# A change to a kernel

A Trainium2 kernel in Tile for eight cores. Each change is traced through the code before it is run; then its result is given, and at the end why.

## The inputs

From the reference program:

~~~python
D_MODEL = 1024
BATCH = 1
SEQ = 1024
DEPTH = 1
GDN_HEADS = 4
GDN_HEAD_DIM = 128
GDN_WIDTH = GDN_HEADS * GDN_HEAD_DIM
GDN_CONV = 4
GDN_CHUNK = 64
NSA_Q_HEADS = 8
NSA_KV_HEADS = 2
NSA_HEAD_DIM = 64
NSA_WIDTH = NSA_Q_HEADS * NSA_HEAD_DIM
NSA_KV_WIDTH = NSA_KV_HEADS * NSA_HEAD_DIM
NSA_CMP_LEN = 32
NSA_CMP_STRIDE = 16
NSA_CMP_HIDDEN = 256
NSA_SEL_LEN = 64
NSA_TOPN = 16
NSA_WINDOW = 512
NSA_QBLOCK = 64
NSA_FORCE_SCORE = 1e4
NEG_INF = -1e30
MIX_WIDTH = GDN_WIDTH + NSA_WIDTH
IN_SIZES = (GDN_WIDTH, GDN_WIDTH, GDN_WIDTH, GDN_WIDTH, GDN_HEADS, GDN_HEADS,
            NSA_WIDTH, NSA_KV_WIDTH, NSA_KV_WIDTH, NSA_KV_WIDTH, NSA_KV_WIDTH,
            NSA_KV_WIDTH, NSA_KV_WIDTH, 3 * NSA_Q_HEADS)
IN_WIDTH = 4 * GDN_WIDTH + 2 * GDN_HEADS + NSA_WIDTH + 6 * NSA_KV_WIDTH + 3 * NSA_Q_HEADS
D_FF = 2816
LN_EPS = 1e-5
RMS_EPS = 1e-6
L2_EPS = 1e-6
DN_ALPHA = (2 * DEPTH) ** 0.25
DN_BETA = (8 * DEPTH) ** -0.25
~~~

The reference program's inputs, by name, type and shape, before any split over the cores:

~~~text
x: bfloat16 [1, 1024, 1024]
ln1_g: bfloat16 [1, 1024]
ln1_b: bfloat16 [1, 1024]
ffn1_wg: bfloat16 [1, 1024, 2816]
ffn1_wu: bfloat16 [1, 1024, 2816]
ffn1_wd: bfloat16 [1, 2816, 1024]
w_in: bfloat16 [1, 1024, 3360]
gdn_conv_w: bfloat16 [1, 4, 1536]
gdn_a_log: bfloat16 [1, 4]
gdn_dt_bias: bfloat16 [1, 4]
gdn_norm_w: bfloat16 [1, 128]
nsa_cmp_pos_k: bfloat16 [1, 32, 64]
nsa_cmp_pos_v: bfloat16 [1, 32, 64]
nsa_cmp_k_w1: bfloat16 [1, 2048, 256]
nsa_cmp_k_w2: bfloat16 [1, 256, 64]
nsa_cmp_v_w1: bfloat16 [1, 2048, 256]
nsa_cmp_v_w2: bfloat16 [1, 256, 64]
w_out: bfloat16 [1, 1024, 1024]
ln2_g: bfloat16 [1, 1024]
ln2_b: bfloat16 [1, 1024]
ffn2_wg: bfloat16 [1, 1024, 2816]
ffn2_wu: bfloat16 [1, 1024, 2816]
ffn2_wd: bfloat16 [1, 2816, 1024]
ln3_g: bfloat16 [1, 1024]
ln3_b: bfloat16 [1, 1024]
~~~

## The kernel

This version passes the check below. Parts that the changes do not touch are left out, as marked.

~~~python
import numpy as np
import concourse.bass as bass
from concourse import mybir
from concourse.libnrt import PhysicalAddress, get_dma_mask_from_physical, logical_to_physical_core_id
from concourse.kernels.custom_comms.operand import DstId, remote_transfer
BF = mybir.dt.bfloat16
F32 = mybir.dt.float32
ACT = mybir.ActivationFunctionType
ALU = mybir.AluOpType
AX = mybir.AxisListType
NEG = -1e30
ALPHA = 2.0 ** 0.25
G8 = [list(range(8))]
G2 = [[0, 1], [2, 3], [4, 5], [6, 7]]
def input_shard_spec():
    return {
        "x": (None, ("core_a", "core_b"), None),
        "ffn1_wg": (None, None, "hbm"),
        "ffn1_wu": (None, None, "hbm"),
        "ffn1_wd": (None, "hbm", None),
        "ffn2_wg": (None, None, "hbm"),
        "ffn2_wu": (None, None, "hbm"),
        "ffn2_wd": (None, "hbm", None),
    }
def _consts():
# ... lines 26 to 38 left out
    U = (i[:, None] <= i[None, :]).astype(bf)
# ... lines 40 to 56 left out
def kernel(tc, ins, outs):
# ... lines 58 to 69 left out
    with tc.manual_schedule(engines={mybir.EngineType.SP, mybir.EngineType.PE, mybir.EngineType.DVE, mybir.EngineType.Activation}), tc.sbuf_pool(name="wreg", bufs=1) as wp, tc.sbuf_pool(name="sb", bufs=1) as sb, \
# ... lines 71 to 73 left out
        def place(pool, base, phase, shape, dt, name, bufs=1):
            o = cur.get(phase, base)
            n = int(np.prod(shape[1:])) * mybir.dt.size(dt)
            n = (n + 31) // 32 * 32
            cur[phase] = o + n * bufs
            return lambda: pool.tile(list(shape), dt, name=name, tag=f"{phase}_{name}", offset=o, bufs=bufs)
        def ovt(phase, shape, dt, name):
            return place(ov, 0, f"ov{phase}", shape, dt, name)()
        def bank(name="pb", shape=(128, 512), dt=F32, tag="pb"):
            return pp.tile(list(shape), dt, name=name, tag=tag, bufs=4)
        def nbank(name="pn", shape=(128, 512), dt=F32):
            return bank(name, shape, dt, "pn")
# ... lines 86 to 88 left out
        cb = sb.tile([128, 12 * 128], BF, name="cb")
# ... lines 90 to 92 left out
        def lev(l):
            return cb[:, 128 * (5 + l):128 * (6 + l)]
        FC = [(0, 256), (256, 640), (640, 1024), (1024, 1408)]
        def load_ffn(L, behind=None, between=lambda n: None):
            wg, wu, off = [], [], 0
            for n, (a, b) in enumerate(FC):
                for lst, nm in ((wg, "wg"), (wu, "wu")):
                    t = wp.tile([128, 8, b - a], BF, name=f"{L}{nm}{n}", offset=off)
                    off += 8 * (b - a) * 2
                    dma = nc.sync.dma_start(out=t[:], in_=ins[f"{L}_{nm}"][0, :, a:b].rearrange("(k p) f -> p k f", p=128))
                    if behind is not None and len(wu) == 0 and len(wg) == 0:
                        after(dma, behind)
                    lst.append(t)
                between(n)
            wd = []
            for n, (a, b) in enumerate(((0, 6), (6, 11))):
                t = wp.tile([128, b - a, 1024], BF, name=f"{L}wd{n}", offset=off)
                off += (b - a) * 2048
                nc.sync.dma_start(out=t[:], in_=ins[f"{L}_wd"][0, a * 128:b * 128, :].rearrange("(k p) f -> p k f", p=128))
                wd.append(t)
            return wg, wu, wd
        U = sb.tile([128, 128], BF, name="U")
        mc = sb.tile([128, 64], BF, name="mc")
        mct = sb.tile([64, 128], BF, name="mct")
        cw = place(ov, 22016, "ov_cw", [4, 1536], BF, "cw")()
        lnr = rot.tile([32, 128], BF, name="lnr", bufs=1)
        pos = sb.tile([32, 2, 64], BF, name="pos")
        ga = sb.tile([128, 8], BF, name="ga")
        nw = sb.tile([128, 128], BF, name="nw")
        w2 = sb.tile([128, 2, 2, 64], BF, name="w2c")
        kall = sb.tile([128, 8, 2, 2, 128], BF, name="kall")
        vall = sb.tile([128, 8, 2, 2, 65], BF, name="vall")
        kwin = sb.tile([128, 4, 2, 128], BF, name="kwin")
        for t in (kall[64:128, :, 0], kwin[64:128]):
            nc.gpsimd.memset(t, 0.0)
        def small_loads(n):
            dma = nc.sync.dma_start
            if n == 1:
                dma(out=ga[:, 0:4], in_=ins["gdn_a_log"][0:1, :].partition_broadcast(128))
                dma(out=ga[:, 4:8], in_=ins["gdn_dt_bias"][0:1, :].partition_broadcast(128))
                dma(out=cw[:], in_=ins["gdn_conv_w"][0, :, :])
                for i, nm in enumerate(("ln1_g", "ln1_b", "ln2_g", "ln2_b")):
                    dma(out=lnr[8 * i:8 * i + 8, :], in_=ins[nm][0, :].rearrange("(k p) -> k p", p=128))
            if n == 2:
                dma(out=cb[:, 128:], in_=cb_d[:, 128:])
                dma(out=U[:], in_=U_d[:, :])
                dma(out=nw[:], in_=ins["gdn_norm_w"][0:1, :].partition_broadcast(128))
                dma(out=mc[:], in_=mc_d[bass.ds(pid_sp, 1), :, :].rearrange("o q n -> (o q) n"))
                dma(out=mct[:], in_=mct_d[bass.ds(pid_sp, 1), :, :].rearrange("o q n -> (o q) n"))
            if n == 3:
                dma(out=pos[:, 0, :], in_=ins["nsa_cmp_pos_k"][0, :, :])
                dma(out=pos[:, 1, :], in_=ins["nsa_cmp_pos_v"][0, :, :])
                for kd, s in enumerate("kv"):
                    dma(out=w2[:, kd], in_=ins[f"nsa_cmp_{s}_w2"][0, :, :].rearrange("(t r) d -> r t d", r=128))
                dma(out=kall[64:66, :, 0], in_=krow_d[bass.ds(pid_sp, 1), :, :].rearrange("o r (a c d) -> (o r) a c d", a=8, c=2))
                dma(out=kwin[64:66], in_=wrow_d[bass.ds(pid_sp, 1), :, :].rearrange("o r (a c d) -> (o r) a c d", a=4, c=2))
        W1 = load_ffn("ffn1", between=small_loads)
        R2 = 67584
        off = R2
        CH = [(2056, 2824), (2824, 3360), (1536, 2048), (512, 1024), (0, 512), (1024, 1536)]
        xown = lambda k: x1T[:, k, :]
        win = []
        for n, (a, b) in enumerate(CH):
            t = wp.tile([128, 8, b - a], BF, name=f"win{n}", offset=off)
            off += 8 * (b - a) * 2
            win.append(t)
        def load_win(n):
            a, b = CH[n]
            return nc.sync.dma_start(out=win[n][:], in_=ins["w_in"][0, :, a:b].rearrange("(k p) f -> p k f", p=128))
        def wcol(k, a, n):
            for i, (lo, hi) in enumerate(CH):
                if lo <= a and a + n <= hi:
                    return win[i][:, k, a - lo:a - lo + n]
            raise AssertionError
        lnp = {}
        def load_ln(nm):
            for s in ("g", "b"):
                t = sb.tile([128, 1024], BF, name=f"{nm}{s}", tag=f"ln{s}")
                nc.sync.dma_start(out=t[:], in_=ins[f"{nm}_{s}"][0:1, :].partition_broadcast(128))
                lnp[nm, s] = t
        def after(dma, inst):
            tc.add_manual_dep(dma.ins, inst.ins.name, mybir.DependencyInfo(mybir.DependencyClass.Sync, mybir.DependencyReason.DATA), reason="load pacing")
        wba = sb.tile([128, 8, 8], BF, name="wba")
        nc.sync.dma_start(out=wba[:], in_=ins["w_in"][0, :, 2048:2056].rearrange("(k p) f -> p k f", p=128))
        load_win(1)
        kown = sb.tile([128, 2, 2, 128], BF, name="kown")
        nc.gpsimd.memset(kown[64:128], 0.0)
        nc.gpsimd.memset(kown[64:66], 1.0)
        nc.gpsimd.memset(kown[64:65], 0.0)
        qT = sb.tile([128, 2, 4, 128], BF, name="qT")
        nc.gpsimd.memset(qT[64:128], 0.0)
        nc.gpsimd.memset(qT[64:65], 1.0)
        kcmp = sb.tile([128, 2, 64], BF, name="kcmp")
        nc.gpsimd.memset(kcmp[64:128], 0.0)
        nc.gpsimd.memset(kcmp[64:66], 1.0)
        nc.gpsimd.memset(kcmp[64:65], 0.0)
        vown = sb.tile([128, 2, 2, 65], BF, name="vown")
        nc.gpsimd.memset(vown[:, :, :, 64:65], 1.0)
        vcmp = sb.tile([64, 2, 65], BF, name="vcmp")
        nc.gpsimd.memset(vcmp[:, :, 64:65], 1.0)
        mhalf = sb.tile([128, 8], F32, name="mhalf")
        nc.gpsimd.memset(mhalf[:], -0.5)
        ones_b = sb.tile([128, 128], BF, name="ones_b")
        nc.gpsimd.memset(ones_b[:], 1.0)
        one_b = sb.tile([128, 1], BF, name="one_b")
        nc.gpsimd.memset(one_b[:], 1.0)
        nm2 = sb.tile([128, 2, 3, 4, 2], BF, name="nm2")
        nc.gpsimd.memset(nm2[:], 1.0)
        def fslice(lst, f):
            for (a, b), t in zip(FC, lst):
                if a <= f * 128 < b:
                    return t, f * 128 - a
        def ffn(W, aT, hT, yo, early, hook=lambda f0: None):
            wg, wu, wd = W
            open_ = {}
            def up(f0, lo, hi):
                nf = min(2, 11 - f0)
                if f0 not in open_:
# ... lines 211 to 216 left out
                if hi == 2:
                    pg, pu = open_.pop(f0)
                    sg = rot.tile([128, 2, 2, 128], BF, name="sg", tag="sg")
# ... lines 220 to 242 left out
            return ym
        xT = ovt(1, [128, 8, 256], BF, "xT")
        for h in range(2):
            pt = bank("pt", (128, 8, 128), BF)
            for k in range(8):
                nc.tensor.transpose(pt[:, k, :], xo[:, h, k * 128:(k + 1) * 128], ident)
            cp2 = nc.vector.tensor_copy if h == 0 else nc.scalar.copy
            cp2(out=xT[:, :, h * 128:(h + 1) * 128], in_=pt[:])
        hT1 = ovt(1, [128, 11, 256], BF, "hT1")
        yo = ovt(1, [128, 1024], BF, "yo")
        yr = ovt(1, [128, 1024], BF, "yr")
        def p2p(dst, transfers_of):
            with tc.collective(replica_groups=G8, shared_outs=[dst], sems=1, alternate_barrier_sems=True) as cc:
                recv = cc.sems[0]
                for arm in tc.SwitchCoreId([mybir.EngineType.Pool], n=128):
                    me = arm.logical % 8
                    base = arm.logical - me
                    trs = []
                    for (r, s_ap, d_ap) in transfers_of(me):
                        pd = logical_to_physical_core_id(base + r, arm.node_id_4, trn_type="TRN2")
                        m = get_dma_mask_from_physical(arm.pa.phys, pd)
                        pa = PhysicalAddress.from_phys(pd)
                        trs.append(remote_transfer(dst_ids=[DstId(rid=pa.rid, pnc=pa.pnc)], dma_engine_mask=m, remote_sem=recv.sem, src=s_ap, dst=d_ap))
                    cc.remote_dma_fused(trs)
                cc.wait_inc(recv, 16, acquire=[dst])
        ea = sb.tile([128, 4], F32, name="ea")
        xa = ovt(1, [128, 1024], F32, "xa")
        cwT = sb.tile([128, 48, 1], BF, name="cwT")
        lnT = sb.tile([128, 4, 8], F32, name="lnT")
        dg = [place(wp, 0, "r1_mid", [128, 16, 128], BF, f"dg{i}") for i in range(3)]
        def setup(f0):
            if f0 == 0:
                nc.scalar.activation(ea[:], ga[:, 0:4], ACT.Exp)
            if f0 == 2:
                nc.vector.tensor_scalar(out=xa[:], in0=xo[:, 0, :], scalar1=2.0 * ALPHA, scalar2=None, op0=ALU.mult)
            if f0 == 4:
                pcw = nbank("pcw", (128, 12, 4), BF)
                for c in range(12):
                    nc.tensor.transpose(pcw[:, c, :], cw[:, c * 128:(c + 1) * 128], ident[0:4, 0:4])
                nc.vector.tensor_scalar(out=cwT[:, :, 0], in0=pcw[:].rearrange("p a b -> p (a b)"), scalar1=0.5, scalar2=None, op0=ALU.mult)
                plr = nbank("plr", (128, 32), BF)
                nc.tensor.transpose(plr[:], lnr[:], ident[0:32, 0:32])
                nc.vector.tensor_copy(out=lnT[:].rearrange("p a b -> p (a b)"), in_=plr[:])
            i = {6: 0, 8: 1, 10: 2}.get(f0)
            if i is not None:
                dg[i] = dg[i]()
                nc.vector.tensor_tensor(out=dg[i][:], in0=ident.unsqueeze(1).broadcast_to([128, 16, 128]), in1=cwT[:, 16 * i:16 * i + 16].broadcast_to([128, 16, 128]), op=ALU.mult)
        ym = ffn(W1, lambda k, lo, hi: xT[:, k, lo * 128:hi * 128], hT1, yo, 0, setup)
        p2p(yr[:], lambda me: [(me ^ 1, yo[:], yr[:])])
        eps_of = {"ln1": 4e-5, "ln2": 1e-5, "ln3": 4e-5}
        def norm(y, halves, nm):
            st = rot.tile([128, 2, 6], F32, name="bnst", tag="bnst")
            for n in range(2):
                halves(n)
                nc.vector.bn_stats(out=st[:, n, :], in_=y[:, n * 512:(n + 1) * 512])
            mv = rot.tile([128, 2], F32, name="mv", tag="mv")
            nc.vector.bn_aggr(out=mv[:], in_=st[:])
            rs = rot.tile([128, 2], F32, name="rs", tag="rs")
            nc.vector.tensor_scalar(out=rs[:, 0:1], in0=mv[:, 1:2], scalar1=eps_of[nm], scalar2=None, op0=ALU.add)
            nc.gpsimd.tensor_tensor(out=rs[:, 0:1], in0=rs[:, 0:1], in1=mhalf[:, 0:1], op=ALU.pow)
            nc.vector.scalar_tensor_tensor(out=rs[:, 1:2], in0=mv[:, 0:1], scalar=-1.0, in1=rs[:, 0:1], op0=ALU.mult, op1=ALU.mult)
            xh = rot.tile([128, 1024], BF, name="xh", tag="xh", bufs=1)
            nc.scalar.activation(xh[:, 0:384], y[:, 0:384], ACT.Identity, scale=rs[:, 0:1], bias=rs[:, 1:2])
            nc.vector.tensor_scalar(out=xh[:, 384:1024], in0=y[:, 384:1024], scalar1=mv[:, 0:1], scalar2=rs[:, 0:1], op0=ALU.subtract, op1=ALU.mult)
            return xh
        def affine(xbf, xh, nm):
            nc.vector.tensor_tensor(out=xbf[:], in0=xh[:], in1=lnp[nm, "g"][:], op=ALU.mult)
            nc.vector.tensor_tensor(out=xbf[:], in0=xbf[:], in1=lnp[nm, "b"][:], op=ALU.add)
        def affine_T(dst, xh, i):
            pts = [bank("pt", (128, 4, 128), BF) for _ in range(2)]
            for k in (4, 0, 5, 1, 6, 2, 7, 3):
                nc.tensor.transpose(pts[k // 4][:, k % 4, :], xh[:, k * 128:(k + 1) * 128], ident)
            for k in (4, 0, 5, 1, 6, 2, 7, 3):
                g, b = lnT[:, i, k:k + 1], lnT[:, i + 1, k:k + 1]
                if k < 4:
                    nc.scalar.activation(dst(k), pts[0][:, k, :], ACT.Identity, scale=g, bias=b)
                else:
                    nc.vector.tensor_scalar(out=dst(k), in0=pts[1][:, k - 4, :], scalar1=g, scalar2=b, op0=ALU.mult, op1=ALU.add)
        y1 = ovt(1, [128, 1024], F32, "y1")
        got = nc.vector.tensor_tensor(out=xa[:], in0=xa[:], in1=yr[:], op=ALU.add)
        after(load_win(3), got)
        load_win(4)
        load_win(5)
        xh = norm(y1, lambda n: nc.vector.tensor_tensor(out=y1[:, n * 512:(n + 1) * 512], in0=ym[n][:], in1=xa[:, n * 512:(n + 1) * 512], op=ALU.add), "ln1")
        halk = ovt(2, [128, 9, 4, 3], BF, "halk")
        halo = ovt(2, [128, 10, 56], BF, "halo")
        nc.vector.memset(halk[:, 0], 0.0)
        nc.vector.memset(halo[:, 0], 0.0)
        nc.vector.memset(halo[:, 9], 0.0)
        kc2 = ovt(2, [128, 2, 3, 144], BF, "kc2")
        nc.gpsimd.memset(kc2[:], 0.0)
        x1T = sb.tile([128, 8, 128], BF, name="x1T")
        affine_T(lambda k: x1T[:, k, :], xh, 0)
        def allgather(dsts_srcs):
            with tc.collective(replica_groups=G8, shared_outs=[d for d, _ in dsts_srcs], sems=1) as cc:
                tot = 0
                for d, s in dsts_srcs:
                    tot += cc.remote_dma_broadcast_einops(d, s, remote_sem=cc.sems[0], repeat="R p f -> S p R f")
                cc.wait_inc(cc.sems[0], tot, acquire=[d for d, _ in dsts_srcs])
        raw = ovt(2, [128, 12, 131], BF, "raw")
        rkc = ovt(2, [128, 2, 144], BF, "rkc")
        hsk = sb.tile([128, 4, 3], BF, name="hsk")
        hso = sb.tile([128, 56], BF, name="hso")
        tiny = sb.tile([128, 1], F32, name="tiny")
        table = lambda f: nc.scalar.activation(tiny[:], mhalf[:, 0:1], f)
        table(ACT.Softplus)
        def project(i, tails):
            for j0 in (0, 2):
                pr = bank("pr", (128, 2, 128))
                for j in range(2):
                    for k in range(8):
                        nc.tensor.matmul(pr[:, j, :], lhsT=wcol(k, (4 * i + j0 + j) * 128, 128), rhs=xown(k), start=(k == 0), stop=(k == 7))
                c = cp[j0 // 2]
                c(tails[:, j0:j0 + 2, :], pr[:, :, 125:128])
                c(raw[:, 4 * i + j0:4 * i + j0 + 2, 3:131], pr[:])
        cp = (lambda out, in_: nc.vector.tensor_copy(out=out, in_=in_), lambda out, in_: nc.scalar.copy(out=out, in_=in_))
        tails = hso[:, 0:24].rearrange("p (k t) -> p k t", t=3)
        project(1, hsk)
        allgather([(halk[:, 1:9].rearrange("p r k t -> p r (k t)"), hsk[:].rearrange("p k t -> p (k t)"))])
        pga = bank("pga", (128, 32))
        for i, (c, n) in enumerate(((2048, 8), (3336, 24))):
            for k in range(8):
                nc.tensor.matmul(pga[:, 8 * i:8 * i + n], lhsT=xown(k), rhs=wba[:, k, :] if i == 0 else wcol(k, c, n), start=(k == 0), stop=(k == 7))
        tt = sb.tile([128, 32], F32, name="tt")
        nc.vector.tensor_scalar(out=tt[:], in0=pga[:], scalar1=-1.0, scalar2=None, op0=ALU.mult)
        nc.vector.tensor_tensor(out=tt[:, 4:8], in0=pga[:, 4:8], in1=ga[:, 4:8], op=ALU.add)
        sp = sb.tile([128, 32], F32, name="sp")
        nc.scalar.activation(sp[:], tt[:], ACT.Softplus)
        table(ACT.Tanh)
        project(0, tails[:, 0:4])
        got = nc.vector.tensor_copy(out=raw[:, 4:8, 0:3], in_=halk[:, bass.ds(pid_v, 1)].rearrange("p o k t -> p (o k) t"))
        after(load_win(0), got)
        def project_nq():
            pq = nbank("pq", (128, 4, 128))
            for j in range(4):
                for k in range(8):
                    nc.tensor.matmul(pq[:, j, :], lhsT=wcol(k, 2056 + j * 128, 128), rhs=xown(k), start=(k == 0), stop=(k == 7))
            qv = qT[0:64].rearrange("p v (j h) t -> p (v j) h t", h=2)
            for h in range(2):
                nc.scalar.mul(out=qv[:, :, h, :], in_=pq[h * 64:(h + 1) * 64], mul=0.125)
        def project_kcvc():
            pc = nbank("pc", (128, 2, 128))
            for kd, c in enumerate((2568, 2696)):
                for k in range(8):
                    nc.tensor.matmul(pc[:, kd, :], lhsT=wcol(k, c, 128), rhs=xown(k), start=(k == 0), stop=(k == 7))
            nc.vector.tensor_copy(out=hso[:, 24:56].rearrange("p (a b) -> p a b", b=16), in_=pc[:, :, 0:16])
            nc.vector.tensor_copy(out=rkc[:, :, 0:128], in_=pc[:])
            allgather([(halo[:, 1:9], hso[:])])
        def project_kv():
            pk = bank("pk", (128, 2, 128))
            for i, c in enumerate((2824, 3080)):
                for k in range(8):
                    nc.tensor.matmul(pk[:, i, :], lhsT=wcol(k, c, 128), rhs=xown(k), start=(k == 0), stop=(k == 7))
            for kv in range(2):
                nc.vector.tensor_copy(out=kown[0:64, :, kv, :], in_=pk[kv * 64:(kv + 1) * 64, :, :])
            pv = bank("pv", (128, 2, 2, 64))
            for i, c in enumerate((2952, 3208)):
                for k in range(8):
                    nc.tensor.matmul(pv[:, i].rearrange("p a b -> p (a b)"), lhsT=xown(k), rhs=wcol(k, c, 128), start=(k == 0), stop=(k == 7))
            nc.scalar.copy(out=vown[:, :, :, 0:64], in_=pv[:])
            allgather([(kall[0:64].rearrange("p r a b c -> p r (a b c)"), kown[0:64].rearrange("p a b c -> p (a b c)")),
                       (vall[:].rearrange("p r a b c -> p r (a b c)"), vown[:].rearrange("p a b c -> p (a b c)"))])
        def halos():
            prev = halo[:, bass.ds(pid_v, 1), 0:24].rearrange("p o (k t) -> p (o k) t", t=3)
            got = nc.vector.tensor_copy(out=raw[:, 0:4, 0:3], in_=prev[:, 0:4])
            nc.vector.tensor_copy(out=raw[:, 8:12, 0:3], in_=prev[:, 4:8])
            nc.vector.tensor_copy(out=rkc[:, :, 128:144], in_=halo[:, bass.ds(pid_v + 2, 1), 24:56].rearrange("p o (a b) -> p (o a) b", b=16))
            after(load_win(2), got)
        g = sb.tile([128, 4], F32, name="g")
        nc.vector.scalar_tensor_tensor(out=g[:], in0=sp[:, 4:8], scalar=-1.0, in1=ea[:], op0=ALU.mult, op1=ALU.mult)
        def split3(x, n, name):
            t = sb.tile([128, 3, n], BF, name=name)
            r = sb.tile([128, n], F32, name=name + "r")
            nc.vector.tensor_copy(out=t[:, 0], in_=x)
            for i in (1, 2):
                nc.vector.tensor_tensor(out=r[:], in0=(x if i == 1 else r[:]), in1=t[:, i - 1], op=ALU.subtract)
                nc.vector.tensor_copy(out=t[:, i], in_=r[:])
            return t
        g3 = split3(g[:], 4, "g3")
        ar = sb.tile([128, 5, 4], F32, name="ar")
        nc.vector.tensor_scalar(out=ar[:, 0], in0=sp[:, 0:4], scalar1=-1.0, scalar2=None, op0=ALU.mult)
        ngc = sb.tile([128, 4], F32, name="ngc")
        pgc = bank("pgc", (128, 2, 4))
        for r, w in enumerate((U, ones_b)):
            for i in range(3):
                nc.tensor.matmul(pgc[:, r, :], lhsT=w[:], rhs=g3[:, i], start=(i == 0), stop=(i == 2))
        nc.vector.tensor_copy(out=ar[:, 2:4], in_=pgc[:])
        nc.vector.tensor_tensor(out=ar[:, 1], in0=ar[:, 0], in1=ar[:, 2], op=ALU.add)
        nc.vector.tensor_scalar(out=ngc[:], in0=ar[:, 2], scalar1=-1.0, scalar2=None, op0=ALU.mult)
        v3 = split3(ar[:, 1:3].rearrange("p a b -> p (a b)"), 8, "v3")
        nc.vector.tensor_tensor(out=ar[:, 4], in0=ar[:, 3], in1=ar[:, 2], op=ALU.subtract)
        zs = sb.tile([128, 4, 128], BF, name="zs")
        def silu2(out, u):
            th = rot.tile([128, 512], F32, name="th", tag="th", bufs=1)
            nc.scalar.activation(th[:], u, ACT.Tanh)
            nc.vector.scalar_tensor_tensor(out=out, in0=th[:], scalar=1.0, in1=u, op0=ALU.add, op1=ALU.mult)
        def project_z():
            pz = nbank("pz")
            for k in range(8):
                nc.tensor.matmul(pz[:], lhsT=xown(k), rhs=wcol(k, 1536, 512), start=(k == 0), stop=(k == 7))
            th = rot.tile([128, 512], F32, name="thz", tag="th", bufs=1)
            nc.scalar.activation(th[:], pz[:], ACT.Tanh, scale=0.5)
            fz = zs[:].rearrange("p h d -> p (h d)")
            nc.vector.scalar_tensor_tensor(out=fz, in0=th[:], scalar=1.0, in1=pz[:], op0=ALU.add, op1=ALU.mult)
            nc.vector.scalar_tensor_tensor(out=zs[:], in0=zs[:], scalar=0.5, in1=nw[:].unsqueeze(1).broadcast_to([128, 4, 128]), op0=ALU.mult, op1=ALU.mult)
        mid = lambda shape, dt, name, bufs=1: place(wp, 0, "r1_mid", shape, dt, name, bufs=bufs)
        t3 = lambda shape, dt, name: place(ov, 8192, "ov3", shape, dt, name)()
        w1 = mid([128, 2, 16, 256], BF, "w1c")()
        cv = mid([128, 12, 128], BF, "cv")()
        def conv(i):
            pcv = bank("pcv", (128, 4, 128))
            for j in range(4):
                for t in range(4):
                    nc.tensor.matmul(pcv[:, j, :], lhsT=dg[i][:, 4 * j + t, :], rhs=raw[:, 4 * i + j, t:t + 128], start=(t == 0), stop=(t == 3))
            silu2(cv[:, 4 * i:4 * i + 4, :].rearrange("p a b -> p (a b)"), pcv[:].rearrange("p a b -> p (a b)"))
        sq = t3([128, 2, 4, 128], BF, "sq")
        rn = sb.tile([128, 2, 4], F32, name="rn")
        def norms(i, src):
            nc.vector.tensor_tensor(out=sq[:, i], in0=src, in1=src, op=ALU.mult)
            pss = bank("pss", (128, 4))
            for h in range(4):
                nc.tensor.matmul(pss[:, h:h + 1], lhsT=sq[:, i, h, :], rhs=one_b[:], start=True, stop=True)
            nc.vector.tensor_scalar(out=rn[:, i], in0=pss[:], scalar1=1e-6, scalar2=None, op0=ALU.add)
            nc.gpsimd.tensor_tensor(out=rn[:, i], in0=rn[:, i], in1=mhalf[:, 0:4], op=ALU.pow)
        HP = (slice(0, 2), slice(2, 4))
        ib = ident.unsqueeze(1).broadcast_to([128, 4, 128])
        PT = sb.tile([128, 4, 128], BF, name="PT")
        Us = sb.tile([128, 4, 128], BF, name="Us")
        nW = sb.tile([128, 4, 128], BF, name="nW")
        QS = sb.tile([128, 4, 128], BF, name="QS")
        So = sb.tile([128, 4, 128], BF, name="So")
        ogd = sb.tile([128, 4, 128], BF, name="ogd")
        gte = sb.tile([128, 24], F32, name="gte")
        gate = gte[:].rearrange("p (v g b) -> p b v g", v=2, b=3)
        keep = {}
        vwin = sb.tile([128, 4, 2, 65], BF, name="vwin")
        def window():
            for s in range(4):
                keep["win"] = nc.vector.tensor_copy(out=kwin[0:64, s], in_=kall[0:64, bass.ds((pid_v + (4 + s)) % 8, 1), 1].rearrange("p o c d -> p (o c) d"))
                nc.vector.tensor_copy(out=vwin[:, s], in_=vall[:, bass.ds((pid_v + (4 + s)) % 8, 1), 1].rearrange("p o c d -> p (o c) d"))
            for kd, s in enumerate("kv"):
                dma = nc.sync.dma_start(out=w1[:, kd], in_=ins[f"nsa_cmp_{s}_w1"][0, :, :].rearrange("(p r) h -> r p h", r=128))
        def gdn():
            qcT, kcT = cv[:, 0:4], cv[:, 4:8]
            project(2, tails[:, 4:8])
            conv(1)
            project_kcvc()
            norms(1, kcT)
            rkb = sb.tile([128, 4], BF, name="rkb")
            nc.vector.tensor_copy(out=rkb[:], in_=rn[:, 1])
            E = [t3([128, 4, 128], BF, n) for n in ("EL", "EP")]
            EL, EP = E
            def decay(a):
                pE = bank("pE", (128, 4, 128))
                for h in range(4):
                    for i in range(3):
                        nc.tensor.matmul(pE[:, h, :], lhsT=v3[:, i, 4 * a + h:4 * a + h + 1].broadcast_to([128, 128]), rhs=ident, start=(i == 0), stop=False)
                    nc.tensor.matmul(pE[:, h, :], lhsT=ident, rhs=trimT, start=False, stop=True)
                for h in range(4):
                    nc.scalar.activation(E[a][:, h, :], pE[:, h, :], ACT.Exp, bias=ngc[:, h:h + 1])
            decay(0)
            project_kv()
            pbc = bank("pbc", (128, 4, 128))
            for h in range(4):
                nc.tensor.matmul(pbc[:, h, :], lhsT=rkb[:, h:h + 1].broadcast_to([128, 128]), rhs=ident, start=True, stop=True)
            knT = t3([128, 4, 128], BF, "knT")
            nc.vector.tensor_tensor(out=knT[:], in0=kcT, in1=pbc[:], op=ALU.mult)
            halos()
            pkk = bank("pkk", (128, 4, 128))
            for h in range(4):
                nc.tensor.matmul(pkk[:, h, :], lhsT=knT[:, h, :], rhs=knT[:, h, :], start=True, stop=True)
            project_nq()
            conv(0)
            sc = sb.tile([128, 5, 4, 1], F32, name="sc")
            nc.scalar.activation(sc[:].rearrange("p a b o -> p (a b o)"), ar[:].rearrange("p a b -> p (a b)"), ACT.Exp)
            nc.scalar.activation(gte[:], sp[:, 8:32], ACT.Exp, scale=-1.0)
            LT = t3([128, 4, 128], BF, "LT")
            nc.vector.tensor_tensor(out=LT[:], in0=pkk[:], in1=EL[:], op=ALU.mult)
            nB = []
            for l in range(7):
                t = t3([128, 4, 128], BF, f"nB{l}")
                eng = nc.vector if l < 3 else nc.gpsimd
                eng.tensor_tensor(out=t[:], in0=LT[:], in1=lev(l).unsqueeze(1).broadcast_to([128, 4, 128]), op=ALU.mult)
                if l == 0:
                    nc.vector.tensor_tensor(out=t[:], in0=t[:], in1=ib, op=ALU.add)
                nB.append(t)
            mk = {n: [place(ov, 8192, "ov3", [128, 2, 128], BF, f"{n}{a}", bufs=2) for a in range(2)] for n in ("Z", "X", "XT")}
            XT = [nB[0][:, HP[a]] for a in range(2)]
            X = []
            for a in range(2):
                px = bank("px", (128, 2, 128), BF)
                for h in range(2):
                    nc.tensor.transpose(px[:, h, :], XT[a][:, h, :], ident)
                x = mk["X"][a]()
                cp[a](x[:], px[:])
                X.append(x)
            for i in (1, 4):
                nc.vector.tensor_tensor(out=sc[:, i, :, 0], in0=sc[:, i, :, 0], in1=rn[:, 1], op=ALU.mult)
            window()
            yield 1
            rhsT = mid([128, 4, 256], BF, "rhsT")()
            kd_ = mid([128, 4, 128], BF, "kd")()
            qe = mid([128, 4, 128], BF, "qe")()
            glI = mid([128, 4, 128], BF, "glI")()
            b4 = lambda i: sc[:, i].broadcast_to([128, 4, 128])
            def side(l):
                if l == 1:
                    conv(2)
                    decay(1)
                    norms(0, qcT)
                if l == 2:
                    project_z()
                    pm = nbank("pm", (128, 4, 128))
                    for h in range(4):
                        nc.tensor.matmul(pm[:, h, :], lhsT=knT[:, h, :], rhs=qcT[:, h, :], start=True, stop=True)
                    nc.vector.tensor_tensor(out=PT[:], in0=pm[:], in1=EP[:], op=ALU.mult)
                if l in (3, 4, 5):
                    c0 = {3: 8, 4: 4, 5: 0}[l]
                    pn = nbank("pn", (128, 4, 128), BF)
                    for h in range(4):
                        nc.tensor.transpose(pn[:, h, :], cv[:, c0 + h, :], ident)
                    if l == 3:
                        nc.vector.tensor_tensor(out=rhsT[:, :, 0:128], in0=pn[:], in1=b4(0), op=ALU.mult)
                        nc.vector.tensor_tensor(out=glI[:], in0=ib, in1=b4(3), op=ALU.mult)
                    elif l == 4:
                        nc.vector.tensor_tensor(out=rhsT[:, :, 128:256], in0=pn[:], in1=b4(1), op=ALU.mult)
                        nc.vector.tensor_tensor(out=kd_[:], in0=pn[:], in1=b4(4), op=ALU.mult)
                    else:
                        nc.vector.tensor_tensor(out=qe[:], in0=pn[:], in1=b4(2), op=ALU.mult)
            for l in range(1, 7):
                Z = []
                for a in range(2):
                    pz_ = bank("pZ", (128, 2, 128))
                    nc.tensor.matmul(pz_[:], lhsT=ident, rhs=ib[:, 0:2], start=True, stop=True)
                    for h in range(2):
                        nc.tensor.matmul(pz_[:, h, :], lhsT=nB[l][:, 2 * a + h, :], rhs=X[a][:, h, :], start=False, stop=True, skip_group_check=True)
                    z = mk["Z"][a]()
                    cp[1](z[:], pz_[:])
                    Z.append(z)
                nX, nXT = [], []
                for a in range(2):
                    if l < 6:
                        pxx = bank("pxx", (128, 2, 128))
                        for h in range(2):
                            nc.tensor.matmul(pxx[:, h, :], lhsT=XT[a][:, h, :], rhs=Z[a][:, h, :], start=True, stop=True)
                        x = mk["X"][a]()
                        cp[1](x[:], pxx[:])
                        nX.append(x)
                    pxt = bank("pxt", (128, 2, 128))
                    for h in range(2):
                        nc.tensor.matmul(pxt[:, h, :], lhsT=Z[a][:, h, :], rhs=XT[a][:, h, :], start=True, stop=True)
                    xt = mk["XT"][a]()
                    cp[1 if l < 6 else a](xt[:], pxt[:])
                    nXT.append(xt)
                X, XT = nX, nXT
                side(l)
                yield 2
            MB = [mid([128, 2, 2, 128], BF, f"MB{a}")() for a in range(2)]
# ... lines 601 to 647 left out
            rq = sb.tile([128, 4], F32, name="rq")
            nc.vector.tensor_scalar(out=rq[:], in0=rn[:, 0], scalar1=float(128.0 ** -0.5), scalar2=None, op0=ALU.mult)
            osq = rot.tile([128, 4, 128], BF, name="osq", tag="osq", bufs=1)
            oss = sb.tile([128, 4], F32, name="oss")
            for h in range(4):
                nc.scalar.activation(osq[:, h, :], pOg[:, h, :], ACT.Square, scale=rq[:, h:h + 1], accum_out=oss[:, h:h + 1])
            nc.vector.tensor_scalar(out=oss[:], in0=oss[:], scalar1=1.0 / 128, scalar2=1e-6, op0=ALU.mult, op1=ALU.add)
            orr = sb.tile([128, 4, 1], F32, name="orr")
            nc.gpsimd.tensor_tensor(out=orr[:, :, 0], in0=oss[:], in1=mhalf[:, 0:4], op=ALU.pow)
            yield 2
            nc.vector.tensor_tensor(out=orr[:, :, 0], in0=orr[:, :, 0], in1=rq[:], op=ALU.mult)
            for h in range(4):
                nc.vector.scalar_tensor_tensor(out=ogd[:, h, :], in0=pOg[:, h, :], scalar=orr[:, h, :], in1=zs[:, h, :], op0=ALU.mult, op1=ALU.mult)
        onsa = sb.tile([128, 8, 64], BF, name="onsa")
        def branch_tiles(br, kv):
            if br == 1:
                return [(kown[:, 0, kv, :], vown[:, 0, kv, :], trim, trimT, 128)] + \
                       [(kall[:, j, 0, kv, :], vall[:, j, 0, kv, :], None, None, 128) for j in range(7)]
            if br == 2:
                return [(kown[:, 1, kv, :], vown[:, 1, kv, :], trim, trimT, 128)] + \
                       [(kwin[:, s, kv, :], vwin[:, s, kv, :], wm if s == 0 else None, wmT if s == 0 else None, 128) for s in range(4)]
            return [(kcmp[:, kv, :], vcmp[:, kv, :], mc[:], mct[:], 64)]
        mx = sb.tile([128, 2, 4, 2, 8], F32, name="mx")
        mm = sb.tile([128, 2, 3, 4], F32, name="mm")
        x1 = sb.tile([128, 1024], BF, name="x1", tag="x1")
# ... lines 673 to 687 left out
        def maxima_cmp(kv):
            pS = nbank("pSc", (128, 4, 64))
            for gq in range(4):
                nc.tensor.matmul(pS[:, gq, :], lhsT=qT[:, kv, gq, :], rhs=kcmp[:, kv, :], start=True, stop=False)
                nc.tensor.matmul(pS[:, gq, :], lhsT=ident, rhs=mc[:], start=False, stop=True)
            nc.vector.tensor_reduce(out=mm[:, kv, 0], in_=pS[:], axis=AX.X, op=ALU.max)
            nc.vector.tensor_scalar(out=nm2[:, kv, 0, :, 1], in0=mm[:, kv, 0], scalar1=-1e29, scalar2=-1.0, op0=ALU.max, op1=ALU.mult)
        mkpe = place(wp, R2 + 16384, "r2_pe", [128, 4, 128], BF, "pe", bufs=4)
        obs = {}
        def prep(br, kv):
            pr_ = nbank("pmr", (128, 4, 128))
            for gq in range(4):
                nc.tensor.matmul(pr_[64:66, gq, :], lhsT=nm2[:, kv, br, gq, :], rhs=ident, start=True, stop=True)
            qa = rot.tile([128, 4, 128], BF, name="qa", tag="qa")
            nc.vector.tensor_copy(out=qa[:], in_=qT[:, kv])
            nc.scalar.copy(out=qa[64:66], in_=pr_[64:66])
            return qa
        def finish(br, kv, po):
            cf = rot.tile([128, 4, 1], F32, name="cf", tag="cf")
            nc.vector.tensor_scalar(out=cf[:, :, 0], in0=po[:, :, 64], scalar1=1e-30, scalar2=None, op0=ALU.max)
            nc.vector.reciprocal(out=cf[:], in_=cf[:])
            nc.vector.tensor_tensor(out=cf[:, :, 0], in0=cf[:, :, 0], in1=gate[:, br, kv], op=ALU.mult)
            ob = rot.tile([128, 4, 64], F32, name="ob", tag="ob", bufs=3)
            nc.vector.tensor_tensor(out=ob[:], in0=po[:, :, 0:64], in1=cf[:].broadcast_to([128, 4, 64]), op=ALU.mult)
            if kv in obs:
                last = len(obs[kv][1]) == 2
                dst = onsa[:, 4 * kv:4 * kv + 4, :] if last else ob[:]
                nc.vector.tensor_tensor(out=dst, in0=obs[kv][0][:], in1=ob[:], op=ALU.add)
            obs[kv] = (ob, obs.get(kv, (None, []))[1] + [br])
        def attend(order):
            steps = [(o, i) for o in order for i in range(len(branch_tiles(*o)))]
            D = 2
# ... lines 720 to 746 left out
        def nsa():
# ... lines 748 to 775 left out
            pcol = sb.tile([128, 4, 1], F32, name="pcol")
            nc.vector.tensor_copy(out=pcol[:], in_=ph[:, :, 16:17])
            hx = sb.tile([128, 4, 16], F32, name="hx")
            nc.vector.tensor_tensor(out=hx[:], in0=ph[:, :, 0:16], in1=pcol[:].broadcast_to([128, 4, 16]), op=ALU.add)
            h2 = sb.tile([128, 4, 16], F32, name="h2")
            nc.vector.tensor_tensor(out=h2[:], in0=hx[:], in1=hx[:], op=ALU.mult)
            nc.vector.tensor_scalar(out=h2[:], in0=h2[:], scalar1=0.044715, scalar2=1.0, op0=ALU.mult, op1=ALU.add)
            nc.vector.tensor_tensor(out=h2[:], in0=h2[:], in1=hx[:], op=ALU.mult)
            nc.vector.tensor_scalar(out=h2[:], in0=h2[:], scalar1=float(-2.0 * np.sqrt(2.0 / np.pi)), scalar2=80.0, op0=ALU.mult, op1=ALU.min)
            h3 = sb.tile([128, 4, 16], F32, name="h3")
            nc.scalar.activation(h3[:], h2[:], ACT.Exp)
            yield
            nc.vector.tensor_scalar(out=h3[:], in0=h3[:], scalar1=1.0, scalar2=None, op0=ALU.add)
            nc.vector.reciprocal(out=h3[:], in_=h3[:])
            hg = sb.tile([128, 4, 16], BF, name="hg")
# ... lines 791 to 795 left out
            cown = sb.tile([64, 2, 16], BF, name="cown")
            nc.vector.tensor_copy(out=cown[:], in_=pcm[:])
            call = sb.tile([64, 8, 2, 2, 8], BF, name="call")
            allgather([(call[:].rearrange("p r a b c -> p r (a b c)"), cown[:].rearrange("p a b -> p (a b)"))])
            for _ in m0:
                yield
# ... lines 802 to 810 left out
            vcT = sb.tile([64, 2, 64], BF, name="vcT")
# ... lines 812 to 830 left out
        mixT = sb.tile([128, 8, 128], BF, name="mixT", tag="mixT")
# ... lines 832 to 843 left out
        table(ACT.Silu)
        xh2 = norm(y2, lambda n: nc.vector.scalar_tensor_tensor(out=y2[:, n * 512:(n + 1) * 512], in0=x1[:, n * 512:(n + 1) * 512], scalar=ALPHA, in1=pw[n][:], op0=ALU.mult, op1=ALU.add), "ln2")
        x2T = ovt(4, [128, 2, 8, 128], BF, "x2T")
        affine_T(lambda k: x2T[:, 0, k, :], xh2, 2)
        p2p(x2T[:, 1], lambda me: [(me ^ 1, x2T[:, 0], x2T[:, 1])])
        x2 = sb.tile([128, 8, 128], BF, name="x2", tag="mixT").rearrange("p a b -> p (a b)")
# ... lines 850 to 857 left out
        nc.vector.tensor_scalar(out=x2a[:], in0=x2[:], scalar1=2.0 * ALPHA, scalar2=None, op0=ALU.mult)
        nc.vector.tensor_tensor(out=x2a[:], in0=x2a[:], in1=yr2[:], op=ALU.add)
        y3 = ovt(4, [128, 1024], F32, "y3")
        xh3 = norm(y3, lambda n: nc.vector.tensor_tensor(out=y3[:, n * 512:(n + 1) * 512], in0=ym2[n][:], in1=x2a[:, n * 512:(n + 1) * 512], op=ALU.add), "ln3")
        x3 = sb.tile([128, 1024], BF, name="x3", tag="x1")
        affine(x3, xh3, "ln3")
# ... lines 864 to 879 left out
~~~

## The check

Each version is built for the chip and then run in the instruction-level simulator with its race detector on. The run must end, and the outputs must be finite and agree with the reference within bounds. A version can fail by a data race, a semaphore race, a deadlock, NaN or inf, wrong values, a read of memory that it has not written, or a refusal by the build. The simulator fills memory that was never written with NaN and refuses most reads of bytes that still belong to an earlier tile. Tile gives a tile its slot at its first write; tiles of one tag take their slots in the order in which the code first writes them, while other ready work may be reordered; a deadlock over slots is found when the kernel is built.

## Change 1, to the kernel above

~~~diff
--- before.py
+++ after.py
@@ -149,7 +149,7 @@
         W1 = load_ffn("ffn1", between=small_loads)
         R2 = 67584
         off = R2
-        CH = [(2056, 2824), (2824, 3360), (1536, 2048), (512, 1024), (0, 512), (1024, 1536)]
+        CH = [(2056, 2568), (2568, 3360), (1536, 2048), (512, 1024), (0, 512), (1024, 1536)]
         xown = lambda k: x1T[:, k, :]
         win = []
         for n, (a, b) in enumerate(CH):
@@ -298,8 +298,7 @@
             mv = rot.tile([128, 2], F32, name="mv", tag="mv")
             nc.vector.bn_aggr(out=mv[:], in_=st[:])
             rs = rot.tile([128, 2], F32, name="rs", tag="rs")
-            nc.vector.tensor_scalar(out=rs[:, 0:1], in0=mv[:, 1:2], scalar1=eps_of[nm], scalar2=None, op0=ALU.add)
-            nc.gpsimd.tensor_tensor(out=rs[:, 0:1], in0=rs[:, 0:1], in1=mhalf[:, 0:1], op=ALU.pow)
+            nc.gpsimd.tensor_scalar(out=rs[:, 0:1], in0=mv[:, 1:2], scalar1=eps_of[nm], scalar2=-0.5, op0=ALU.add, op1=ALU.pow)
             nc.vector.scalar_tensor_tensor(out=rs[:, 1:2], in0=mv[:, 0:1], scalar=-1.0, in1=rs[:, 0:1], op0=ALU.mult, op1=ALU.mult)
             xh = rot.tile([128, 1024], BF, name="xh", tag="xh", bufs=1)
             nc.scalar.activation(xh[:, 0:384], y[:, 0:384], ACT.Identity, scale=rs[:, 0:1], bias=rs[:, 1:2])
@@ -387,7 +386,6 @@
                     nc.tensor.matmul(pc[:, kd, :], lhsT=wcol(k, c, 128), rhs=xown(k), start=(k == 0), stop=(k == 7))
             nc.vector.tensor_copy(out=hso[:, 24:56].rearrange("p (a b) -> p a b", b=16), in_=pc[:, :, 0:16])
             nc.vector.tensor_copy(out=rkc[:, :, 0:128], in_=pc[:])
-            allgather([(halo[:, 1:9], hso[:])])
         def project_kv():
             pk = bank("pk", (128, 2, 128))
             for i, c in enumerate((2824, 3080)):
@@ -462,8 +460,7 @@
             pss = bank("pss", (128, 4))
             for h in range(4):
                 nc.tensor.matmul(pss[:, h:h + 1], lhsT=sq[:, i, h, :], rhs=one_b[:], start=True, stop=True)
-            nc.vector.tensor_scalar(out=rn[:, i], in0=pss[:], scalar1=1e-6, scalar2=None, op0=ALU.add)
-            nc.gpsimd.tensor_tensor(out=rn[:, i], in0=rn[:, i], in1=mhalf[:, 0:4], op=ALU.pow)
+            nc.gpsimd.tensor_scalar(out=rn[:, i], in0=pss[:], scalar1=1e-6, scalar2=-0.5, op0=ALU.add, op1=ALU.pow)
         HP = (slice(0, 2), slice(2, 4))
         ib = ident.unsqueeze(1).broadcast_to([128, 4, 128])
         PT = sb.tile([128, 4, 128], BF, name="PT")
@@ -482,14 +479,9 @@
                 nc.vector.tensor_copy(out=vwin[:, s], in_=vall[:, bass.ds((pid_v + (4 + s)) % 8, 1), 1].rearrange("p o c d -> p (o c) d"))
             for kd, s in enumerate("kv"):
                 dma = nc.sync.dma_start(out=w1[:, kd], in_=ins[f"nsa_cmp_{s}_w1"][0, :, :].rearrange("(p r) h -> r p h", r=128))
+        project_kcvc()
         def gdn():
             qcT, kcT = cv[:, 0:4], cv[:, 4:8]
-            project(2, tails[:, 4:8])
-            conv(1)
-            project_kcvc()
-            norms(1, kcT)
-            rkb = sb.tile([128, 4], BF, name="rkb")
-            nc.vector.tensor_copy(out=rkb[:], in_=rn[:, 1])
             E = [t3([128, 4, 128], BF, n) for n in ("EL", "EP")]
             EL, EP = E
             def decay(a):
@@ -501,23 +493,28 @@
                 for h in range(4):
                     nc.scalar.activation(E[a][:, h, :], pE[:, h, :], ACT.Exp, bias=ngc[:, h:h + 1])
             decay(0)
-            project_kv()
+            conv(1)
+            project(2, tails[:, 4:8])
+            allgather([(halo[:, 1:9], hso[:])])
+            norms(1, kcT)
+            rkb = sb.tile([128, 4], BF, name="rkb")
+            nc.vector.tensor_copy(out=rkb[:], in_=rn[:, 1])
             pbc = bank("pbc", (128, 4, 128))
             for h in range(4):
                 nc.tensor.matmul(pbc[:, h, :], lhsT=rkb[:, h:h + 1].broadcast_to([128, 128]), rhs=ident, start=True, stop=True)
             knT = t3([128, 4, 128], BF, "knT")
             nc.vector.tensor_tensor(out=knT[:], in0=kcT, in1=pbc[:], op=ALU.mult)
+            project_kv()
             halos()
             pkk = bank("pkk", (128, 4, 128))
             for h in range(4):
                 nc.tensor.matmul(pkk[:, h, :], lhsT=knT[:, h, :], rhs=knT[:, h, :], start=True, stop=True)
-            project_nq()
-            conv(0)
             sc = sb.tile([128, 5, 4, 1], F32, name="sc")
             nc.scalar.activation(sc[:].rearrange("p a b o -> p (a b o)"), ar[:].rearrange("p a b -> p (a b)"), ACT.Exp)
             nc.scalar.activation(gte[:], sp[:, 8:32], ACT.Exp, scale=-1.0)
             LT = t3([128, 4, 128], BF, "LT")
             nc.vector.tensor_tensor(out=LT[:], in0=pkk[:], in1=EL[:], op=ALU.mult)
+            project_nq()
             nB = []
             for l in range(7):
                 t = t3([128, 4, 128], BF, f"nB{l}")
@@ -539,6 +536,7 @@
             for i in (1, 4):
                 nc.vector.tensor_tensor(out=sc[:, i, :, 0], in0=sc[:, i, :, 0], in1=rn[:, 1], op=ALU.mult)
             window()
+            conv(0)
             yield 1
             rhsT = mid([128, 4, 256], BF, "rhsT")()
             kd_ = mid([128, 4, 128], BF, "kd")()
~~~

### Trace

1. Hunks in diff order.
   - `CH`: the first two ranges become (2056, 2568) and (2568, 3360), so `win0` and `win1` change width, and `win1` its offset.
   - `norm`: the add and the pow become one `nc.gpsimd.tensor_scalar` from `mv[:, 1:2]` into `rs[:, 0:1]`.
   - `project_kcvc`: its `allgather` of `hso` is removed.
   - `norms`: the add and the pow become one `nc.gpsimd.tensor_scalar` from `pss[:]` into `rn[:, i]`.
   - `project_kcvc()` is called before `gdn` is defined.
   - In `gdn`, `conv(1)`, `project(2)`, the `allgather`, `norms(1)` and `rkb` follow `decay(0)`. `project_kv` follows `knT`, `project_nq` follows `LT`, and `conv(0)` follows `window()`.

2. `CH`: does every `wcol` call still fall inside one range?
   - `project_nq`: 2056 + 128j with j = 0..3 ends at 2568, inside `win0`.
   - `project_kcvc`: 2568 and 2696 end at 2824, inside `win1`.
   - `project_kv`: 2824, 2952, 3080 and 3208, the last ending at 3336, inside `win1`.
   - Gates: 3336 + 24 = 3360, inside `win1`.
   - Widths: 512 + 792 = 1304, as 768 + 536 = 1304 before. The total is unchanged and `win2` onward keep their offsets.
   - `win0` occupies 8192 bytes from R2 and `win1` 12672 bytes after it.
   No assertion in `wcol` fires.

3. Are the columns loaded before use? `load_win(1)` is issued early, so the moved `project_kcvc` has its weights. It no longer depends on `win0`. `load_win(0)` is paced by `got`, the copy from `halk`, which needs only the first allgather, and `project_nq` runs later still. `mkpe` starts at R2+16384, now inside `win1` (R2+8192 to R2+20864). It was also inside the old `win1` (R2+12288 to R2+20864), and its slots come after the last `win1` reader, `project_kv`, which precedes attention in `gdn`. The attend lines are left out, so nothing more is claimed there.

4. `norm`: `mv` and `rs` are `rot` tiles of F32; `mv` is written by `bn_aggr` on Vector and read on GpSimd, which writes `rs`. Both lie in a pool that also holds `bnst` and `xh`, and DMA and GpSimd use that pool, so it is SBUF. The value is (var + eps)^-0.5, the former formula. Tile supplies the cross-engine wait. No fault shows.

5. `allgather` of `hso`: which writes must precede it? Columns 0:12 come from `project(0, tails[:, 0:4])`, 12:24 from `project(2, tails[:, 4:8])`, and 24:56 from `project_kcvc`. All three stand above the moved `allgather([(halo[:, 1:9], hso[:])])`. Its reader `halos()` comes later. The `hso` source is therefore complete.

6. `conv(1)` before `project(2)`: it reads `raw[:, 4:8]`, whose body came from `project(1)` and whose three head columns came from `halk`. `project(2)` writes rows 8 to 11 only. `conv(0)` reads rows 0 to 3, whose heads `halos()` writes earlier. Its result `cv[:, 0:4]` is first read by `norms(0, qcT)` in `side(1)`, after the yield. `kcT` is written by `conv(1)` before `norms(1, kcT)`. These moves keep each producer ahead of its reader.

7. `norms`: which memory does the new instruction read? `pss = bank("pss", (128, 4))`, and `bank` allocates from `pp`. The matmul `nc.tensor.matmul(pss[:, h:h + 1], ...)` writes it, and TensorE writes only PSUM, so `pss` is a PSUM tile. The new line is `nc.gpsimd.tensor_scalar(out=rn[:, i], in0=pss[:], ...)`: a GpSimd instruction with a PSUM input.

   The removed line had `nc.vector.tensor_scalar` read `pss` and let GpSimd see only `rn` and `mhalf`, both `sb` tiles. The Trainium skill's PSUM page states that GpSimd can never touch PSUM and that any such operand fails the back end's BIR verifier. The engine is named explicitly, so nothing reroutes it as `nc.any` would. `norms(1, kcT)` is reached unconditionally in `gdn`, and `norms(0, qcT)` repeats it.

8. Remaining moves: `project_kv` now issues its gather after the `hso` gather, as before. `knT` needs only `kcT` and `pbc`. `window()` still follows `project_kv`, so `kall` and `vall` have their writer first. `LT` needs `pkk` and `EL`, both above it. `w1` is loaded in `window()`, independent of `conv(0)`.

9. Weighing: the reordering and the column split close on the printed lines. The PSUM operand of the GpSimd instruction in `norms` is certain on every schedule, and it is met when the instruction is built or verified, before any simulation. The forecast is that the build refuses the kernel.

Verdict before the run: the build refuses it (chance of passing: 3 in 100).

### Result

The version was refused by the build.

~~~text
AssertionError: tensor_scalar on nc.gpsimd: op0=add and op1=pow must each be one of bypass, add, subtract, mult, max, min, is_equal, is_gt, is_ge, is_le, is_lt, the Pool engine's TENSOR_SCALAR op set (neuron-cc: NCC_IXCG966 "Instruction engine check failed (Pool)"; a bit-vector op pair is a Vector-engine-only form there, NCC_IBIR766). not_equal and the bit-vector ops run on nc.vector.tensor_scalar; divide, pow, mod and abs_max on neither engine's tensor_scalar
~~~

## Trying a fix

The message refuses a `tensor_scalar` on `nc.gpsimd` with `op0=add` and `op1=pow`: add is in the Pool set, pow is in neither engine's `tensor_scalar`. The change wrote this pair in `norm` and in `norms`. The "ln1" call of `norm` precedes `gdn`, so its line is reached first; step 4 checked only its memory and formula. Step 7 found another fault, the PSUM input in `norms`, which this refusal precedes.

The repair must take pow out of both lines. The passing kernel already computes it by `nc.gpsimd.tensor_tensor` with `mhalf`. In `norm`, `mv` is in SBUF, so the add can stay on GpSimd, as the change wanted. In `norms`, `pss` is in PSUM, so the add must leave GpSimd; here it returns to Vector.

~~~diff
--- before.py
+++ after.py
@@ -299,5 +299,6 @@
             nc.vector.bn_aggr(out=mv[:], in_=st[:])
             rs = rot.tile([128, 2], F32, name="rs", tag="rs")
-            nc.gpsimd.tensor_scalar(out=rs[:, 0:1], in0=mv[:, 1:2], scalar1=eps_of[nm], scalar2=-0.5, op0=ALU.add, op1=ALU.pow)
+            nc.gpsimd.tensor_scalar(out=rs[:, 0:1], in0=mv[:, 1:2], scalar1=eps_of[nm], scalar2=None, op0=ALU.add)
+            nc.gpsimd.tensor_tensor(out=rs[:, 0:1], in0=rs[:, 0:1], in1=mhalf[:, 0:1], op=ALU.pow)
             nc.vector.scalar_tensor_tensor(out=rs[:, 1:2], in0=mv[:, 0:1], scalar=-1.0, in1=rs[:, 0:1], op0=ALU.mult, op1=ALU.mult)
             xh = rot.tile([128, 1024], BF, name="xh", tag="xh", bufs=1)
@@ -461,5 +462,6 @@
             for h in range(4):
                 nc.tensor.matmul(pss[:, h:h + 1], lhsT=sq[:, i, h, :], rhs=one_b[:], start=True, stop=True)
-            nc.gpsimd.tensor_scalar(out=rn[:, i], in0=pss[:], scalar1=1e-6, scalar2=-0.5, op0=ALU.add, op1=ALU.pow)
+            nc.vector.tensor_scalar(out=rn[:, i], in0=pss[:], scalar1=1e-6, scalar2=None, op0=ALU.add)
+            nc.gpsimd.tensor_tensor(out=rn[:, i], in0=rn[:, i], in1=mhalf[:, 0:4], op=ALU.pow)
         HP = (slice(0, 2), slice(2, 4))
         ib = ident.unsqueeze(1).broadcast_to([128, 4, 128])
~~~

Both pow operations return to the form that passed, and GpSimd no longer reads PSUM. The only new form is a single add on GpSimd, which the message lists as allowed; Tile orders the pow after it. No tile or space is added. The reordered `gdn` keeps every printed producer before its reader and the gathers in their old order. What remains is a fault in the reordering that the early refusal hid, likely only through left-out lines. Chance of passing: 86 in 100.

The patched version passed the check.

The run confirms that a single `add` on GpSimd and the split power pass; the version was not run on a chip. The patch cures the fault for the check. It gives up the fusion in both places, and in `norms` the add leaves GpSimd. In `norm`, the add could equally return to Vector. No run tested either hunk alone. Step 4 did not check "only its memory and formula": it also names the cross-engine wait.

## Why change 1 failed

The rule that decides the case comes from the message: each op of a GpSimd `tensor_scalar` must be in the Pool engine's set, and `pow` is not. Before the change the add ran on Vector, and the power was a GpSimd `tensor_tensor`, to which that set does not apply.

A second rule, from the Trainium skill's PSUM page, bars GpSimd from PSUM. The Vector add protected `norms` from it, since GpSimd then saw only `rn` and `mhalf`.

On a chip. The build refuses this version, so no program exists and nothing reaches a chip.

The trace in hindsight. The outcome was right, but for a cause other than the one reported: the message reports the op pair, while step 7 decided on the PSUM operand. That operand is a real violation by the PSUM page, which no run shows; the patched version does not have it.

Step 4 is false at "No fault shows.": it never compared the ops with the set that Pool accepts.

Step 9 rests the forecast on the PSUM operand alone and misses the op pair, which is what the build reported. Its words on the reordering and the column split hold. Step 7 overlooked the same pair in the `norms` line.

The patched version keeps the reordering and the column split, which settles those doubts for the check. Step 3's remark on `mkpe` leaned on the left-out attend lines.

To carry over. When a change writes a `tensor_scalar` on GpSimd, fused or not, check each op against the set that the Pool engine's `tensor_scalar` accepts. For any GpSimd instruction, check that no operand lies in PSUM.
